# A change to a kernel

A Trainium2 kernel in Tile for eight cores. Each change is traced through the code before it is run; then its result is given, and at the end why.

## The reference

~~~python
import math
import jax, jax.numpy as jnp
from jax import lax
import numpy as np
D_MODEL = 1024
BATCH = 1
SEQ = 512
DEPTH = 2
MLA_HEADS = 8
MLA_Q_LORA = 256
MLA_KV_LORA = 128
MLA_NOPE = 64
MLA_ROPE = 32
MLA_V = 64
MLA_WIDTH = MLA_HEADS * MLA_V
DIFF_HEADS = 4
DIFF_HEAD_DIM = 64
DIFF_WIDTH = DIFF_HEADS * 2 * DIFF_HEAD_DIM
DIFF_ROT = DIFF_HEAD_DIM // 4
ROPE_THETA = 500000.0
Q_BLOCK = 128
DEEPNORM_ALPHA = (2 * DEPTH) ** 0.25
DEEPNORM_BETA = (8 * DEPTH) ** -0.25
LN_EPS = 1e-5
RMS_EPS = 1e-6
IN_SPLITS = (MLA_Q_LORA, MLA_KV_LORA, MLA_ROPE, MLA_WIDTH,
             DIFF_WIDTH, DIFF_WIDTH, DIFF_WIDTH, DIFF_WIDTH, 2 * D_MODEL)
IN_COLS = sum(IN_SPLITS)
kernel_name = "hybrid_mla_diffattn_gated_deepnorm"
def _rms_norm(x, g, eps=RMS_EPS):
    xf = x.astype(jnp.float32)
    y = xf * lax.rsqrt(jnp.mean(xf * xf, axis=-1, keepdims=True) + eps)
    return (y * g.astype(jnp.float32)).astype(x.dtype)
def _layer_norm(x, g, b, eps=LN_EPS):
    xf = x.astype(jnp.float32)
    mu = jnp.mean(xf, axis=-1, keepdims=True)
    var = jnp.mean(jnp.square(xf - mu), axis=-1, keepdims=True)
    y = (xf - mu) * lax.rsqrt(var + eps)
    return (y * g.astype(jnp.float32) + b.astype(jnp.float32)).astype(x.dtype)
def _rotary(x, rot_dim):
    seq = x.shape[1]
    half = rot_dim // 2
    inv_freq = ROPE_THETA ** (-jnp.arange(half, dtype=jnp.float32) / half)
    ang = jnp.arange(seq, dtype=jnp.float32)[:, None] * inv_freq[None, :]
    shape = (seq,) + (1,) * (x.ndim - 3) + (half,)
    cos = jnp.cos(ang).reshape(shape)
    sin = jnp.sin(ang).reshape(shape)
    xr = x[..., :rot_dim].astype(jnp.float32)
    x1, x2 = xr[..., :half], xr[..., half:]
    rot = jnp.concatenate([x1 * cos - x2 * sin, x2 * cos + x1 * sin], axis=-1).astype(x.dtype)
    return jnp.concatenate([rot, x[..., rot_dim:]], axis=-1)
def _split_cols(h):
    parts, start = [], 0
    for size in IN_SPLITS:
        parts.append(h[..., start:start + size])
        start += size
    return parts
def _dense_attention(q, k, v, scale):
    b, h, s, dk = q.shape
    nb = s // Q_BLOCK
    qb = q.reshape(b, h, nb, Q_BLOCK, dk).transpose(2, 0, 1, 3, 4)
    def one_block(q_blk):
        sc = jnp.einsum('bhqd,bhkd->bhqk', q_blk, k, preferred_element_type=jnp.float32) * scale
        p = jax.nn.softmax(sc, axis=-1).astype(v.dtype)
        return jnp.einsum('bhqk,bhkd->bhqd', p, v)
    o = lax.map(one_block, qb)
    return o.transpose(1, 2, 0, 3, 4).reshape(b, h, s, v.shape[-1])
def _differential_attention(q, k, v, lam, scale):
    b, h, two, s, d = q.shape
    nb = s // Q_BLOCK
    qb = q.reshape(b, h, two, nb, Q_BLOCK, d).transpose(3, 0, 1, 2, 4, 5)
    def one_block(q_blk):
        sc = jnp.einsum('bhmqd,bhmkd->bhmqk', q_blk, k, preferred_element_type=jnp.float32) * scale
        p = jax.nn.softmax(sc, axis=-1)
        p_diff = (p[:, :, 0] - lam * p[:, :, 1]).astype(v.dtype)
        return jnp.einsum('bhqk,bhkd->bhqd', p_diff, v)
    o = lax.map(one_block, qb)
    return o.transpose(1, 2, 0, 3, 4).reshape(b, h, s, v.shape[-1])
def setup_float32(seed: int = 0) -> dict:
    key = jax.random.key(0)
    ks = jax.random.split(key, 16)
    f32 = jnp.float32
    def nrm(k, shape, scale):
        return jax.random.normal(k, shape, f32) * scale
    return {
        "x": jax.random.normal(ks[0], (BATCH, SEQ, D_MODEL), f32),
        "w_in": nrm(ks[1], (DEPTH, D_MODEL, IN_COLS), D_MODEL ** -0.5),
        "g_q": 1.0 + nrm(ks[2], (DEPTH, MLA_Q_LORA), 0.02),
        "w_q_up": nrm(ks[3], (DEPTH, MLA_Q_LORA, MLA_HEADS * (MLA_NOPE + MLA_ROPE)), MLA_Q_LORA ** -0.5),
        "g_kv": 1.0 + nrm(ks[4], (DEPTH, MLA_KV_LORA), 0.02),
        "w_kv_up": nrm(ks[5], (DEPTH, MLA_KV_LORA, MLA_HEADS * (MLA_NOPE + MLA_V)), MLA_KV_LORA ** -0.5),
        "diff_lambda": nrm(ks[6], (DEPTH, 4, DIFF_HEAD_DIM), 0.1),
        "g_diff": 1.0 + nrm(ks[7], (DEPTH, 2 * DIFF_HEAD_DIM), 0.02),
        "w_branch_a": nrm(ks[8], (DEPTH, MLA_WIDTH, D_MODEL), MLA_WIDTH ** -0.5),
        "w_branch_b": nrm(ks[9], (DEPTH, DIFF_WIDTH, D_MODEL), DIFF_WIDTH ** -0.5),
        "b_merge": nrm(ks[10], (DEPTH, 2 * D_MODEL), 0.02),
        "w_out": nrm(ks[11], (DEPTH, D_MODEL, D_MODEL), D_MODEL ** -0.5 * DEEPNORM_BETA),
        "ln_gamma": 1.0 + nrm(ks[12], (DEPTH, D_MODEL), 0.02),
        "ln_beta": nrm(ks[13], (DEPTH, D_MODEL), 0.02),
    }
def reference_float32(x, w_in, g_q, w_q_up, g_kv, w_kv_up, diff_lambda, g_diff,
              w_branch_a, w_branch_b, b_merge, w_out, ln_gamma, ln_beta):
    b, s, _ = x.shape
    mla_scale = 1.0 / math.sqrt(MLA_NOPE + MLA_ROPE)
    diff_scale = 1.0 / math.sqrt(DIFF_HEAD_DIM)
    for l in range(DEPTH):
        h = x @ w_in[l]
        c_q, c_kv, k_r, gate_a, q_d, k_d, v_d, gate_b, gates = _split_cols(h)
        q_a = (_rms_norm(c_q, g_q[l]) @ w_q_up[l]).reshape(b, s, MLA_HEADS, MLA_NOPE + MLA_ROPE)
        q_a = jnp.concatenate([q_a[..., :MLA_NOPE], _rotary(q_a[..., MLA_NOPE:], MLA_ROPE)], axis=-1)
        kv = (_rms_norm(c_kv, g_kv[l]) @ w_kv_up[l]).reshape(b, s, MLA_HEADS, MLA_NOPE + MLA_V)
        k_rope = _rotary(k_r, MLA_ROPE)
        k_a = jnp.concatenate(
            [kv[..., :MLA_NOPE], jnp.broadcast_to(k_rope[:, :, None, :], (b, s, MLA_HEADS, MLA_ROPE))], axis=-1)
        v_a = kv[..., MLA_NOPE:]
        o_a = _dense_attention(q_a.transpose(0, 2, 1, 3), k_a.transpose(0, 2, 1, 3),
                               v_a.transpose(0, 2, 1, 3), mla_scale)
        y_a = o_a.transpose(0, 2, 1, 3).reshape(b, s, MLA_WIDTH) * jax.nn.silu(gate_a)
        y_a = y_a @ w_branch_a[l]
        q_b = _rotary(q_d.reshape(b, s, DIFF_HEADS, 2, DIFF_HEAD_DIM), DIFF_ROT)
        k_b = _rotary(k_d.reshape(b, s, DIFF_HEADS, 2, DIFF_HEAD_DIM), DIFF_ROT)
        v_b = v_d.reshape(b, s, DIFF_HEADS, 2 * DIFF_HEAD_DIM)
        lam_init = 0.8 - 0.6 * math.exp(-0.3 * l)
        lp = diff_lambda[l].astype(jnp.float32)
        lam = jnp.exp(jnp.sum(lp[0] * lp[1])) - jnp.exp(jnp.sum(lp[2] * lp[3])) + lam_init
        o_b = _differential_attention(q_b.transpose(0, 2, 3, 1, 4), k_b.transpose(0, 2, 3, 1, 4),
                                      v_b.transpose(0, 2, 1, 3), lam, diff_scale)
        o_b = _rms_norm(o_b, g_diff[l], eps=1e-5) * (1.0 - lam_init)
        y_b = o_b.transpose(0, 2, 1, 3).reshape(b, s, DIFF_WIDTH) * jax.nn.silu(gate_b)
        y_b = y_b @ w_branch_b[l]
        g = jax.nn.sigmoid(gates + b_merge[l])
        merged = g[..., :D_MODEL] * y_a + g[..., D_MODEL:] * y_b
        out = merged @ w_out[l]
        x = _layer_norm(DEEPNORM_ALPHA * x + out, ln_gamma[l], ln_beta[l])
    return x
_drawn_inputs = setup_float32
def setup_float32(seed=0):
    import zlib
    import numpy as np
    out = dict(_drawn_inputs(seed))
    spreads = {}
    factors = {'g_q': 8.0,
     'w_q_up': 3.677,
     'g_kv': 8.0,
     'w_kv_up': 3.32,
     'diff_lambda': 3.052,
     'g_diff': 8.0,
     'w_branch_a': 3.306,
     'b_merge': 8.0}
    for name, (base, spread) in spreads.items():
        noise = np.random.default_rng([zlib.crc32(name.encode()), seed]).standard_normal(out[name].shape)
        drawn = base * np.exp(spread * noise) if base else spread * noise
        out[name] = __import__('jax').numpy.asarray(drawn.astype(out[name].dtype))
    for name, factor in factors.items():
        out[name] = (out[name] * factor).astype(out[name].dtype)
    return out
def setup_inputs():
    return {k: jnp.asarray(v).astype(jnp.bfloat16) for k, v in setup_float32(0).items()}
def reference(**inputs):
    out = reference_float32(**{k: v.astype(jnp.float32) for k, v in inputs.items()})
    return jax.tree.map(lambda v: v.astype(jnp.bfloat16), out)
~~~

## The kernel

This version passes the check below. Parts that the changes do not touch are left out, as marked.

~~~python
import math
import numpy as np
from concourse import mybir
import concourse.bass as bass
from concourse.replica_groups import PhysicalAddress, get_dma_mask_from_physical, logical_to_physical_core_id
BF = mybir.dt.bfloat16
HF = mybir.dt.float16
F32 = mybir.dt.float32
AF = mybir.ActivationFunctionType
ALU = mybir.AluOpType
AX = mybir.AxisListType
ROPE_THETA = 500000.0
ALPHA = 4 ** 0.25
G8 = [list(range(8))]
def input_shard_spec():
    c8 = ("core_a", "core_b", "hbm")
    return {
        "w_q_up": (None, None, c8),
        "w_kv_up": (None, None, c8),
    }
def _angles(half):
    inv = ROPE_THETA ** (-np.arange(half, dtype=np.float32) / np.float32(half))
    return np.arange(512, dtype=np.float32)[:, None] * inv.astype(np.float32)[None, :]
# ... lines 24 to 26 left out
    tm = np.concatenate([cos.T, cos.T, sin.T, sin.T], axis=0) / math.sqrt(96.0)
# ... lines 28 to 49 left out
def place(ops, tiles, pools):
    LAT = {True: 0.08, False: 0.2}
# ... lines 52 to 57 left out
    def tail(n):
        if n not in rank:
            rank[n] = by[n][2] + by[n][8] + max([tail(m) + LAT[by[m][1] == by[n][1]] for m in succ[n]], default=0.0)
        return rank[n]
# ... lines 62 to 97 left out
def kernel(tc, ins, outs):
# ... lines 99 to 111 left out
    with tc.sbuf_pool(name="const", bufs=1) as cp, \
# ... lines 113 to 116 left out
            tc.tile_pool(name="ps_s", bufs=4, space=bass.MemoryType.PSUM) as ps_s, \
            tc.tile_pool(name="ps_t", bufs=2, space=bass.MemoryType.PSUM) as ps_t, \
            tc.tile_pool(name="ps_a", bufs=2, space=bass.MemoryType.PSUM) as ps_a:
        def pS():
            return ps_s.tile([128, 512], F32, name="pS", tag="s")
        def pA():
            return ps_a.tile([128, 512], F32, name="pA", tag="a")
        def pT(dt=HF):
            return ps_t.tile([128, 1024], dt, name="pT", tag="t")
# ... lines 126 to 128 left out
        def ld(out, in_):
            if hold[0]:
                held.append((out, in_))
                return
            i = nc.sync.dma_start(out=out, in_=in_)
            if gate[0] is not None:
                tc.add_manual_dep(i.ins, gate[0].ins.name, mybir.DependencyInfo(mybir.DependencyClass.Sync, mybir.DependencyReason.DATA), reason="load order")
        xall = cp.tile([128, 4, 1024], BF, name="xall")
        idb = cp.tile([128, 128], BF, name="idb")
        wc = wp.tile([128, 8, 512], BF, name="wc")
        nc.gpsimd.memset(wc[:, :, 416:512], 0.0)
        def load_c(l):
            for j in range(2):
                ld(out=wc[:, 4 * j:4 * j + 4, 0:416], in_=w_in[l, j * 512:(j + 1) * 512, 0:416].rearrange("(k p) c -> p k c", p=128))
        def load_mla(l):
            w = wp.tile([128, 2, 96], BF, name=f"wqraw{l}")
            ld(out=w[:], in_=ins["w_q_up"][l, :, :].rearrange("(k p) c -> p k c", p=128))
            wkv = wp.tile([128, 128], BF, name=f"wkv{l}")
            ld(out=wkv[:], in_=ins["w_kv_up"][l, :, :])
            return w, wkv
        wqs = [wp.tile([128, 2, 128], BF, name=f"wq{l}") for l in range(2)]
        def prep_mla(l, after=None):
            w, wq = mraw[l][0], wqs[l]
            m_ = [nc.gpsimd.tensor_copy(out=wq[:, :, 0:96], in_=w[:]),
                  nc.gpsimd.tensor_scalar_mul(out=wq[:, :, 96:112], in0=w[:, :, 80:96], scalar1=-1.0),
                  nc.gpsimd.tensor_copy(out=wq[:, :, 112:128], in_=w[:, :, 64:80])]
            if after is not None:
                for i in m_:
                    tc.add_manual_dep(i.ins, after.ins.name, mybir.DependencyInfo(mybir.DependencyClass.NoSync, mybir.DependencyReason.SCHED_ONLY), reason="order")
        bases = (928, 1440, 1952, 2464)
        def load_d(l, j):
            w = wp.tile([128, 8, 128], BF, name=f"wd{j}", tag=f"wd{j}")
            ld(out=w[:], in_=w_in[l, :, bass.ds(hd * 128 + bases[j], 128)].rearrange("(k p) c -> p k c", p=128))
            return w
        def load_ga(l):
            wga = wp.tile([128, 8, 64], BF, name="wga", tag="wga")
            ld(out=wga[:], in_=w_in[l, :, bass.ds(pid * 64 + 416, 64)].rearrange("(k p) c -> p k c", p=128))
            return wga
        def load_gates(l):
            wg = wp.tile([128, 8, 256], BF, name="wg", tag="wg")
            for j in range(2):
                ld(out=wg[:, 4 * j:4 * j + 4, :], in_=w_in[l, j * 512:(j + 1) * 512, bass.ds(pid * 256 + 2976, 256)].rearrange("(k p) c -> p k c", p=128))
            return wg
        def load_branches(l):
            wbb = wp.tile([128, 4, 1024], BF, name="wbb", tag="wbb")
            for j in range(2):
                ld(out=wbb[:, 2 * j:2 * j + 2, :], in_=ins["w_branch_b"][l, j * 256:(j + 1) * 256, :].rearrange("(h v) c -> v h c", v=128))
            wba = wp.tile([128, 4, 1024], BF, name="wba", tag="wba")
            for j in range(2):
                ld(out=wba[:, 2 * j:2 * j + 2, :], in_=ins["w_branch_a"][l, j * 256:(j + 1) * 256, :].rearrange("(h v) c -> v h c", v=128))
            return wba, wbb
        def load_out(l):
            wo = wp2.tile([128, 8, 1024], BF, name="wo", tag="wo")
            for j in range(4):
                ld(out=wo[:, 2 * j:2 * j + 2, :], in_=ins["w_out"][l, j * 256:(j + 1) * 256, :].rearrange("(k p) c -> p k c", p=128))
            return wo
        load_c(0)
        cs = cp.tile([128, 2, 512], HF, name="cs")
# ... lines 187 to 189 left out
        xo = cp.tile([128, 512], BF, name="xo")
        ld(out=xo[:], in_=ins["x"][0, bass.ds(pid * 64, 64), :].rearrange("t (h c) -> (t h) c", h=2))
        krt = cp.tile([128, 64], F32, name="krt")
        gqk = cp.tile([128, 2, 256], BF, name="gqk")
# ... lines 194 to 200 left out
        hmat = cp.tile([128, 4, 128], HF, name="hmat")
        ld(out=hmat[:], in_=hm_d[:, :, :])
        idh, perm = hmat[:, 0, :], hmat[:, 1, :]
        wd = [None] * 4
        wd[1] = load_d(0, 1)
        wd[0] = load_d(0, 0)
# ... lines 207 to 209 left out
        tm = cp.tile([128, 512], F32, name="tm")
        nc.gpsimd.memset(tm[0:64, :], 1.0 / math.sqrt(96.0))
        ld(out=tm[64:128, :], in_=tm_d[:, :])
        hold[0] = True
        wd[2] = load_d(0, 2)
        wga = load_ga(0)
        wd[3] = load_d(0, 3)
        dl = cp.tile([128, 2, 4, 64], BF, name="dl")
        ld(out=dl[:], in_=ins["diff_lambda"][:, :, :].rearrange("l a d -> (l a d)").partition_broadcast(128))
        gdr = cp.tile([128, 2, 128], BF, name="gdr")
        ld(out=gdr[:], in_=ins["g_diff"][:, :].rearrange("l d -> (l d)").partition_broadcast(128))
        bmr = cp.tile([128, 2, 2], BF, name="bmr")
# ... lines 222 to 226 left out
        pmat = cp.tile([128, 2, 128], HF, name="pmat")
        ld(out=pmat[:], in_=pm_d[:, :, :])
        pair = cp.tile([128, 128], F32, name="pair")
        ld(out=pair[:], in_=pair_d[:, :])
        lng = cp.tile([128, 2, 2, 512], BF, name="lng")
        wo = load_out(0)
        hold[0] = False
        def release(after):
            gate[0] = after
            for o, i in held:
                ld(out=o, in_=i)
            gate[0] = None
        negh = cp.tile([128, 2], F32, name="negh")
        nc.gpsimd.memset(negh[:], -0.5)
        ybs = [cp.tile([128, 8, 64], HF, name=f"ybs{l}") for l in range(2)]
        for l in range(2):
            nc.gpsimd.memset(ybs[l][:], 0.0)
        yhl = [cp.tile([128, 2, 64], HF, name=f"yhl{t}") for t in range(4)]
        for t in range(4):
            nc.gpsimd.memset(yhl[t][:], 0.0)
        wz = cp.tile([128, 512], BF, name="wz")
        nc.vector.memset(wz[:], 0.0)
        og = [cp.tile([128, 8, 256], BF, name=f"og{b}") for b in range(2)]
        for b in range(2):
            nc.vector.memset(og[b][:], 0.0)
        def warm(T, n, w=512):
            for _ in range(n):
                nc.tensor.matmul(T[:, 0:w], lhsT=wz[:, 0:128], rhs=wz[:, 0:w], start=True, stop=True)
        order = tc.manual_schedule(engines={mybir.EngineType.PE, mybir.EngineType.DVE, mybir.EngineType.Activation})
        order.__enter__()
# ... lines 257 to 261 left out
        C = pA()
# ... lines 263 to 265 left out
        xTo0 = cp.tile([128, 8, 64], BF, name="xTo0")
# ... lines 267 to 270 left out
        xT = cp.tile([128, 8, 512], BF, name="xT0", tag="xTbig")
        def x_tr(T, t):
            for k in range(8):
                nc.tensor.transpose(T[:, k * 128:(k + 1) * 128], xall[:, t, k * 128:(k + 1) * 128], idb[:])
        def x_ev(T, t):
            iv = T[:].rearrange("p (k f) -> p k f", k=8)
            (nc.scalar.copy if t in (1, 3) else nc.vector.tensor_copy)(out=xT[:, :, t * 128:(t + 1) * 128], in_=iv)
        def xt_tile():
            return ps_s.tile([128, 1024], BF, name="xt", tag="s")
# ... lines 280 to 284 left out
        def c_mm(lhs, wc, KO, i0, n):
            i = i0
            for k in range(8):
                for h in range(2):
                    nc.tensor.matmul((C, C2)[h][h * 64:(h + 1) * 64, 0:256], lhsT=lhs(k), rhs=wc[:, KO[k], h * 256:(h + 1) * 256], start=i == 0, stop=i == n - 1)
                i += 1
        colls, blocks, arrive = {}, {}, []
        def enter(key, outs_, n):
            blocks[key] = tc.collective(replica_groups=G8, shared_outs=[o[:] for o in outs_], sems=n, stream=key)
            colls[key] = blocks[key].__enter__()
        def close(key):
            blocks[key].__exit__(None, None, None)
        def a2a(dst, src, i):
            cc = colls["y"]
            inc = cc.remote_dma_broadcast_einops(dst, src, remote_sem=cc.sems[i], rearrange="R P S F -> S P R F")
            arrive.append((i, inc, dst))
        KT = [(k % 2) * 4 + k // 2 for k in range(8)]
        KO = list(range(8))
        c_mm(lambda k: xTo0[:, k, :], wc, KT, 0, 8)
        bmh = cp.tile([128, 2, 2], F32, name="bmh")
        cl = cp.tile([128, 256], F32, name="cl")
        nc.vector.memset(cl[64:128, 128:192], 0.0)
        kvc = cp.tile([128, 129], F32, name="kvc")
        nc.vector.memset(kvc[64:128, 128:129], math.sqrt(128e-6))
        ob = [cp.tile([128, 129], F32, name=f"ob{u}") for u in range(2)]
        for u in range(2):
            nc.vector.memset(ob[u][:, 128:129], math.sqrt(128e-5))
        gds = cp.tile([128, 2, 128], F32, name="gds")
        lam_init = [0.8 - 0.6 * math.exp(-0.3 * i) for i in range(2)]
        lpr = cp.tile([128, 2, 2, 64], F32, name="lpr")
        dlv = dl[:].rearrange("p l (a b) d -> p l a b d", b=2)
        nlam = cp.tile([128, 2], F32, name="nlam")
        lsum = cp.tile([128, 4], F32, name="lsum")
        lexp = cp.tile([128, 4], F32, name="lexp")
        late, khi = {}, []
        vd_last = [None]
        def load_ln(l):
            for i, nm in enumerate(("ln_gamma", "ln_beta")):
                for h in range(2):
                    ld(out=lng[h * 64:(h + 1) * 64, l, i, :], in_=ins[nm][l, h * 512:(h + 1) * 512].partition_broadcast(64))
        def late_loads(after):
            gate[0] = after
            late["wba"], late["wbb"] = load_branches(1)
            late["wo"] = load_out(1)
            gate[0] = None
        for l in range(2):
            last = l == 1
            nv = 1 if last else 2
            junk = sp.tile([128, 384], BF, name="junk")
            junkd = sp.tile([128, 129], BF, name="junkd")
            wq_d, wk_d, wv_d, wgb = wd
            wkv = mraw[l][1]
            def X(k, a=0, n=512):
                return xT[:, k, a:a + n] if l == 0 else xT[k // 4][:, k % 4, a:a + n]
            def xq(k, a=0, n=256):
                return (xT[:, k, :] if l == 0 else xT[k // 4][:, k % 4, :])[:, bass.ds(par_t * 256 + a, n)]
            ops = []
            def op(name, eng, dur, deps, fn, rel=0.0, alloc=None, uses=(), lat=0.0):
                ops.append((name, eng, dur, tuple(deps), fn, rel, alloc, tuple(uses), lat))
            PS = {}
            PM = 0.263
            YP = 128
            GD = HF if last else F32
            R = dict(q=6.8, kdb=0.0, qd=3.0, vd=8.4, ga=9.2, gb=10.7, gm=12.5) if l == 0 else dict(q=0.0, kdb=1.5, qd=0.0, vd=2.0, ga=2.0, gb=2.0, gm=2.0)
            qk = sp.tile([128, 768], HF, name="qk")
            qkc = sp.tile([128, 768], HF, name="qkc")
            qks = sp.tile([128, 768], HF, name="qks")
            qkr = sp.tile([128, 768], HF, name="qkr")
            ds = [sp.tile([128, 2], F32, name=f"ds{u}") for u in range(2)]
            rs = [sp.tile([128, 1], F32, name=f"rs{t}") for t in range(4)]
            rr = [sp.tile([128, 1], F32, name=f"rr{t}") for t in range(4)]
            gts = [sp.tile([128, 8, 64], GD, name=f"gts{l}{j}") for j in range(2)]
            gtg = [sp.tile([128, 8, 64], GD, name=f"gtg{l}{j}") for j in range(2)]
            o2 = [sp.tile([128, 128], F32, name=f"o2{u}") for u in range(2)]
            dr = [sp.tile([128, 2], F32, name=f"dr{u}") for u in range(2)]
            obm = [sp.tile([128, 1], F32, name=f"obm{u}") for u in range(2)]
            obr = [sp.tile([128, 1], F32, name=f"obr{u}") for u in range(2)]
            yb = [sp.tile([128, 128], HF, name=f"yb{u}") for u in range(2)]
            gsab = sp.tile([128, 512], F32, name="gsab")
            th = sp.tile([128, 512], F32, name="th")
            VD = sp.tile([128, 4, 128], HF, name="VD")
            V = sp.tile([128, 2, 256], HF, name="V")
            kh = sp.tile([128, 512], HF, name="kh")
            qh = sp.tile([128, 512], HF, name="qh")
            kl = sp.tile([128, 512], HF, name="kl")
            qf = sp.tile([128, 512], F32, name="qf")
            ql = sp.tile([128, 512], HF, name="ql")
            yas = sp.tile([YP, 8, 64], HF, name=f"yas{l}")
            yag = cp.tile([YP, 8, 64], HF, name=f"yag{l}")
            ybg = cp.tile([128, 8, 64], HF, name="ybg", tag="ybg")
            cg = [sp.tile([128, 2, 2, 512], HF, name=f"cg{i}") for i in range(nv)]
            mm_ = nc.tensor.matmul
            qs = bass.ds(par_v * 256, 256)
            ms = [sp.tile([128, 1], F32, name="ms")]
            rstd = sp.tile([128, 1], F32, name="rstd")
            ra = sp.tile([128, 32], F32, name="ra")
            rb = sp.tile([128, 32], F32, name="rb")
            chl = sp.tile([128, 2, 256], HF, name="chl")
            if last:
                nc.vector.memset(chl[64:128, 0, 128:192], 0.0)
            csend = [sp.tile([128, 4, 64], HF, name=f"csend{i}") for i in range(nv)]
            op("csq", "A", 0.45, [], lambda: nc.scalar.activation(out=junk[0:64, 0:257], in_=C[0:64, 0:257], func=AF.Square, scale=1.0 / 16.0, accum_out=ms[0][0:64, :]))
            def f():
                nc.vector.tensor_copy(out=kvc[64:128, 0:128], in_=C2[64:128, 0:128])
                nc.vector.scalar_tensor_tensor(out=junkd[64:128, :], in0=kvc[64:128, :], scalar=1.0 / 128.0, in1=kvc[64:128, :], op0=ALU.mult, op1=ALU.mult, accum_out=ms[0][64:128, :])
            op("ckq", "D", 0.4, [], f)
            pw = []
            cd = chl[:, 0, :] if last else cl
            op("crs", "G", 0.55, ["csq", "ckq"], lambda: pw.append(nc.gpsimd.tensor_tensor(out=rstd[:], in0=ms[0][:], in1=negh[:, 0:1], op=ALU.pow)))
            def f():
                nc.vector.tensor_mul(out=ra[64:128, :], in0=C2[64:128, 128:160], in1=krt[64:128, 0:32])
                nc.vector.tensor_mul(out=rb[64:128, 0:16], in0=C2[64:128, 144:160], in1=krt[64:128, 32:48])
                nc.vector.tensor_mul(out=rb[64:128, 16:32], in0=C2[64:128, 128:144], in1=krt[64:128, 48:64])
                for c in (192, 224):
                    nc.vector.tensor_add(out=cd[64:128, c:c + 32], in0=ra[64:128, :], in1=rb[64:128, :])
            op("ckr", "D", 0.6, ["ckq"], f)
            def f():
                nc.vector.scalar_tensor_tensor(out=cd[0:64, :], in0=C[0:64, 0:256], scalar=rstd[0:64, :], in1=gqk[0:64, l, :], op0=ALU.mult, op1=ALU.mult)
                nc.vector.scalar_tensor_tensor(out=cd[64:128, 0:128], in0=C2[64:128, 0:128], scalar=rstd[64:128, :], in1=gqk[64:128, l, 0:128], op0=ALU.mult, op1=ALU.mult)
                if not last:
                    nc.vector.tensor_copy(out=chl[:, 0, :], in_=cl[:])
            op("ccl0", "D", 0.7 if last else 1.0, ["crs", "ckr"], f)
            if not last:
                op("ccl1", "D", 0.35, ["ccl0"], lambda: nc.vector.tensor_sub(out=chl[:, 1, :], in0=cl[:], in1=chl[:, 0, :]))
            for i in range(nv):
                def f(i=i):
                    for j in range(2):
                        nc.tensor.transpose(PS[f"ct{i}"][:, j * 128:(j + 1) * 128], chl[:, i, j * 128:(j + 1) * 128], idh)
                op(f"ctr{i}", "P", 0.15, [f"ccl{i}"], f, alloc=("t", f"ct{i}"), uses=[f"ct{i}"])
                def f(i=i):
                    cs_i = (nc.vector.tensor_copy if i else nc.scalar.copy)(out=csend[i][:], in_=PS[f"ct{i}"][:, 0:256].rearrange("p (k f) -> p k f", k=4))
                    cc = colls["c"]
                    cinc[i] = (cc.remote_dma_broadcast_einops(cg[i][:].rearrange("p j g (r f) -> p (j g) r f", r=8), csend[i][:], remote_sem=cc.sems[i], repeat="R p k f -> S p k R f"))
                    if len(cinc) < nv:
                        return
                    for j in range(nv):
                        cc.wait_inc(cc.sems[j], cinc[j], acquire=[cg[j][:]])
                    close("c")
                    enter("y", [yag, ybg] + gtg, 4)
                    if l == 0:
                        release(cs_i)
                    else:
                        gate[0] = cs_i
                        late["wg"] = load_gates(1)
                        gate[0] = None
                op(f"cg{i}", "AD"[i], (0.3, 0.25)[i], [f"ctr{i}"], f, uses=[f"ct{i}"], lat=(2.3, 3.4)[i])
            cinc = {}
            cN = f"cg{nv - 1}"
            def kd(k0, k1, t0, t1):
                for k in range(k0, k1):
                    mm_(PS["KD"][:, t0:t1], lhsT=wk_d[:, KO[k], :], rhs=X(k, t0, t1 - t0), start=k == 0, stop=k == 7)
            if l == 0:
                for t in range(1, 4):
                    op(f"xt{t}", "P", 0.5, [f"xt{t - 1}"] if t > 1 else [], lambda t=t: x_tr(PS[f"xt{t}"], t), rel=(0.0, 0.0, 0.5, 1.0)[t], alloc=("s", f"xt{t}", xt_tile), uses=[f"xt{t}"])
                    op(f"xc{t}", "A" if t != 2 else "D", 0.95 if t != 2 else 0.6, [f"xt{t}"] + (["ccl1"] if t == 2 else []), lambda t=t: x_ev(PS[f"xt{t}"], t), uses=[f"xt{t}"])
                op("kw", "P", 0.6, ["xt3"], lambda: warm(PS["KD"], 2), rel=1.5, alloc=("s", "KD"), uses=["KD"])
                op("kda", "P", 4 * PM, ["kw", "xc1"], lambda: kd(0, 8, 0, 256), rel=1.9, uses=["KD"])
                op("kdb", "P", 4 * PM, ["kda", "ctr1", "xc2", "xc3"], lambda: kd(0, 8, 256, 512), uses=["KD"])
            else:
                op("kda", "P", 4 * PM, [], lambda: kd(0, 4, 0, 512), alloc=("s", "KD"), uses=["KD"])
                op("kdb", "P", 4 * PM, ["kda"], lambda: kd(4, 8, 0, 512), rel=R["kdb"], uses=["KD"])
            op("kde", "A", 0.5, ["kdb"], lambda: nc.scalar.copy(out=qk[:, 256:768], in_=PS["KD"][:]), uses=["KD"])
            for h in range(2):
                def f(h=h):
                    for k in range(4 * h, 4 * h + 4):
                        mm_(PS["QD"][:, 0:256], lhsT=wq_d[:, KO[k], :], rhs=xq(k), start=k == 0, stop=k == 7)
                op(("qda", "qd")[h], "P", 2.1 * PM, ["kdb" if l == 0 else "kda"] if h == 0 else ["qda", "kdb"], f, rel=R["qd"] if l == 0 or h == 0 else 1.5, alloc=("s", "QD") if h == 0 else None, uses=["QD"])
            op("qde", "D", 0.35, ["qd"], lambda: nc.vector.tensor_scalar_mul(out=qk[:, 0:256], in0=PS["QD"][:, 0:256], scalar1=0.125), uses=["QD"])
            op("rk", "P", PM, ["kde"], lambda: mm_(PS["RK"][:], lhsT=perm, rhs=qk[:, 256:768], start=True, stop=True), alloc=("s", "RK"), uses=["RK"])
            op("rq", "P", PM / 2, ["qde"], lambda: mm_(PS["RQ"][:, 0:256], lhsT=perm, rhs=qk[:, 0:256], start=True, stop=True), alloc=("s", "RQ"), uses=["RQ"])
            op("kc", "D", 0.35, ["kde"], lambda: nc.vector.tensor_mul(out=qkc[:, 256:768], in0=qk[:, 256:768], in1=cs[:, 0, :]))
            op("qc", "D", 0.2, ["qde"], lambda: nc.vector.tensor_mul(out=qkc[:, 0:256], in0=qk[:, 0:256], in1=cs[:, 0, qs]))
# ... lines 457 to 460 left out
            for t in range(4):
                def f(t=t):
                    for k in range(8):
                        vd_last[0] = mm_(PS["VD"][:, t * 128:(t + 1) * 128], lhsT=X(k, t * 128, 128), rhs=wv_d[:, KO[k], :], start=k == 0, stop=k == 7)
                    if l == 1 and t == 2:
                        late_loads(vd_last[0])
                op(f"vd{t}", "P", 0.53, [f"vd{t - 1}"] if t else ["kdb"], f, rel=R["vd"], alloc=("a", "VD") if t == 0 else None, uses=["VD"])
            op("vde", "A", 0.5, ["vd3"], lambda: nc.scalar.copy(out=VD[:], in_=PS["VD"][:].rearrange("p (t v) -> p t v", t=4)), uses=["VD"])
            for t in range(4):
                def f(t=t):
                    for k in range(8):
                        mm_(PS["G"][:, t * 64:(t + 1) * 64], lhsT=X(k, t * 128, 128), rhs=wga[:, KO[k], :], start=k == 0, stop=k == 7)
                op(f"ga{t}", "P", 0.3, [f"ga{t - 1}"] if t else ["vd0"], f, rel=R["ga"], alloc=("a", "G") if t == 0 else None, uses=["G"])
            for u in range(2):
                def f(u=u):
                    for k in range(8):
                        mm_(PS["G"][:, 256 + u * 128:256 + (u + 1) * 128], lhsT=xq(k, u * 128, 128), rhs=wgb[:, KO[k], :], start=k == 0, stop=k == 7)
                op(f"gb{u}", "P", 0.53, ["ga3" if u == 0 else "gb0"], f, rel=R["gb"], uses=["G"])
            op("gth", "A", 0.5, ["gb1"], lambda: nc.scalar.activation(out=th[:], in_=PS["G"][:], func=AF.Tanh, scale=0.5), uses=["G"])
            op("gs", "D", 0.6, ["gth"], lambda: nc.vector.scalar_tensor_tensor(out=gsab[:], in0=th[:], scalar=1.0, in1=PS["G"][:], op0=ALU.add, op1=ALU.mult), uses=["G"])
            gsb = sp.tile([128, 256], F32, name="gsb")
            def f():
                for u in range(2):
                    nc.gpsimd.tensor_mul(out=gsb[:, u * 128:(u + 1) * 128], in0=gsab[:, 256 + u * 128:256 + (u + 1) * 128], in1=gds[:, l, :])
            op("gsb", "G", 0.85, ["gs"] + (["lam1"] if l == 0 else []), f)
            def soft_ops(n, sdep, rs_ap, out_key, ev):
                st_ = {}
                def f1():
                    st_["nm"] = pp.tile([128, 1], F32, name="nm", tag="nm")
                    nc.vector.reduce_max(st_["nm"][:], PS[n][:], axis=AX.X, negate=True)
                def f2():
                    st_["P"] = pp.tile([128, 512], HF, name="P", tag="P")
                    nc.scalar.activation(out=st_["P"][:], in_=PS[n][:], func=AF.Exp, bias=st_["nm"][:], accum_out=rs_ap)
                def f3():
                    for k in range(4):
                        nc.tensor.transpose(PS["T" + n][:, k * 128:(k + 1) * 128], st_["P"][:, k * 128:(k + 1) * 128], idh)
                def f4():
                    st_["PT"] = pp.tile([128, 4, 128], HF, name="PT", tag="PT")
                    iv = PS["T" + n][:, 0:512].rearrange("p (k f) -> p k f", k=4)
                    if ev == "A":
                        nc.scalar.copy(out=st_["PT"][:], in_=iv)
                    else:
                        nc.vector.tensor_copy(out=st_["PT"][:], in_=iv)
                op("x" + n, "D", 0.6, [sdep], f1, uses=[n])
                op("e" + n, "A", 0.67, ["x" + n], f2, uses=[n])
                op("t" + n, "P", 0.26, ["e" + n], f3, alloc=("t", "T" + n), uses=["T" + n])
                op(out_key, ev, 0.5 if ev == "A" else 0.35, ["t" + n], f4, uses=["T" + n])
                return st_
            sdst = []
            for u in range(2):
                for m in range(2):
                    n = f"S{u}{m}"
                    def f(u=u, m=m, n=n):
                        ml_ = slice(m * 64, (m + 1) * 64)
                        mm_(PS[n][:], lhsT=qkr[ml_, u * 128:(u + 1) * 128], rhs=qkr[ml_, 256:768], start=True, stop=True)
                    op("m" + n, "P", PM, ["ka", "qa"] + (["mS00"] if n != "S00" else []), f, alloc=("s", n), uses=[n])
                    st_ = soft_ops(n, "m" + n, ds[u][:, m:m + 1], "p" + n, "D")
                    def f(u=u, m=m, st_=st_):
                        o = u * 256 + m * 128
                        for k in range(4):
                            mm_(PS[f"OD{u}"][:, o:o + 128], lhsT=st_["PT"][:, k, :], rhs=VD[:, k, :], start=k == 0, stop=k == 3)
                    op(f"v{n}", "P", 0.26, ["p" + n, "vde"] + ([f"v{sdst[-1]}"] if m else ["ga0"]), f, alloc=(("a", "s")[u], f"OD{u}") if not m else None, uses=[f"OD{u}"])
                    sdst.append(n)
            for s in range(nv):
                def f(s=s):
                    for j in range(2):
                        mm_(PS["Q"][:], lhsT=wq[:, j, :], rhs=cg[s][:, j, 0, :], start=s == 0 and j == 0, stop=s == nv - 1 and j == 1)
                op("q" if s == nv - 1 else "q0", "P", 2 * PM, [f"cg{s}", "wqp"] + (["q0"] if s else []), f, rel=R["q"] if s == nv - 1 else 0.0, alloc=("s", "Q") if s == 0 else None, uses=["Q"])
                def f(s=s):
                    mm_(PS["K"][0:64, :], lhsT=wkv[:, 0:64], rhs=cg[s][:, 0, 1, :], start=s == 0, stop=s == nv - 1)
                op("k" if s == nv - 1 else "k0", "P", PM, ["q" if s == nv - 1 else "q0"] + (["k0"] if s else []), f, alloc=("s", "K") if s == 0 else None, uses=["K"])
            def f():
                for t in range(4):
                    for s in range(nv):
                        mm_(PS["VO"][:, t * 64:(t + 1) * 64], lhsT=cg[s][:, 0, 1, t * 128:(t + 1) * 128], rhs=wkv[:, 64:128], start=s == 0, stop=s == nv - 1)
            op("v", "P", 0.3, ["k"], f, alloc=("s", "VO"), uses=["VO"])
            op("khr", "G", 0.6, ["cg0"], lambda: nc.gpsimd.tensor_copy(out=kh[64:128, :], in_=cg[0][64:128, 1, 1, :]))
            if last:
                op("qh", "D", 0.6, ["q"], lambda: nc.vector.tensor_mul(out=qh[:], in0=PS["Q"][:], in1=tm[:]), uses=["Q"])
                op("kh", "A", 0.5, ["k"], lambda: nc.scalar.copy(out=kh[0:64, :], in_=PS["K"][0:64, :]), uses=["K"])
                sdeps = ["qh", "kh", "khr"]
            else:
                op("qf", "D", 0.6, ["q"], lambda: nc.vector.tensor_mul(out=qf[:], in0=PS["Q"][:], in1=tm[:]), uses=["Q"])
                op("qh", "A", 0.5, ["qf"], lambda: nc.scalar.copy(out=qh[:], in_=qf[:]))
                op("kh", "A", 0.5, ["k"], lambda: nc.scalar.copy(out=kh[0:64, :], in_=PS["K"][0:64, :]), uses=["K"])
                op("kl", "D", 0.6, ["kh"], lambda: nc.vector.tensor_sub(out=kl[0:64, :], in0=PS["K"][0:64, :], in1=kh[0:64, :]), uses=["K"])
                op("klr", "G", 0.6, ["khr", cN], lambda: khi.append(nc.gpsimd.tensor_copy(out=kl[64:128, :], in_=cg[1][64:128, 1, 1, :])))
                op("ql", "D", 0.6, ["qh"], lambda: nc.vector.tensor_sub(out=ql[:], in0=qf[:], in1=qh[:]))
                sdeps = ["qh", "kh", "khr", "kl", "klr", "ql"]
            def f():
                nc.scalar.copy(out=V[:, 0, :], in_=PS["VO"][:, 0:256])
            op("vh", "A", 0.27, ["v"], f, uses=["VO"])
            if not last:
                op("vl", "D", 0.35, ["vh"], lambda: nc.vector.tensor_sub(out=V[:, 1, :], in0=PS["VO"][:, 0:256], in1=V[:, 0, :]), uses=["VO"])
            for t in range(4):
                n = f"M{t}"
                def f(t=t, n=n):
                    sl = slice(t * 128, (t + 1) * 128)
                    mm_(PS[n][:], lhsT=qh[:, sl], rhs=kh[:], start=True, stop=last)
                    if not last:
                        mm_(PS[n][:], lhsT=qh[:, sl], rhs=kl[:], start=False, stop=False)
                        mm_(PS[n][:], lhsT=ql[:, sl], rhs=kh[:], start=False, stop=True)
                op("m" + n, "P", PM if last else 3 * PM, sdeps + (["v"] if t == 3 else []), f, alloc=("s", n), uses=[n])
                st_ = soft_ops(n, "m" + n, rs[t][:], "p" + n, "A" if t == 3 else "D")
                def f(t=t, st_=st_):
                    i = 0
                    for k in range(4):
                        for s in range(nv):
                            mm_(PS[f"O{t % 2}"][:, t * 64:(t + 1) * 64], lhsT=st_["PT"][:, k, :], rhs=V[:, s, k * 64:(k + 1) * 64], start=i == 0, stop=i == 4 * nv - 1)
                            i += 1
                op("v" + n, "P", 0.13 * nv, ["p" + n, "vh" if last else "vl"] + ([f"y{t - 2}"] if t > 1 else []), f, alloc=("s", f"O{t}") if t < 2 else None, uses=[f"O{t % 2}"])
                def f(t=t):
                    Ot = PS[f"O{t % 2}"][:, t * 64:(t + 1) * 64]
                    nc.vector.scalar_tensor_tensor(out=yhl[t][:, bass.ds(par_v, 1), :].rearrange("p o v -> p (o v)"), in0=Ot, scalar=rr[t][:], in1=gsab[:, t * 64:(t + 1) * 64], op0=ALU.mult, op1=ALU.mult)
                op(f"r{n}", "D", 0.08, ["e" + n], lambda t=t: nc.vector.reciprocal(rr[t][:], rs[t][:]))
                op(f"y{t}", "D", 0.2, ["v" + n, "gs", f"r{n}"], f, uses=[f"O{t % 2}"])
            for h in range(2):
                def f(h=h):
                    for t in (2 * h, 2 * h + 1):
                        nc.tensor.transpose(PS[f"ya{h}"][0:YP, (t % 2) * 128:(t % 2 + 1) * 128], yhl[t][:].rearrange("p o v -> p (o v)"), idh)
                op(f"yt{h}", "P", 0.14, ["y0", "y1", "pM3"] if h == 0 else ["y2", "y3", "yt0"], f, alloc=("t", f"ya{h}"), uses=[f"ya{h}"])
            op("ye0", "A", 0.27, ["yt0"], lambda: nc.scalar.copy(out=yas[:, 0:4, :], in_=PS["ya0"][0:YP, 0:256].rearrange("p (s f) -> p s f", s=4)), uses=["ya0"])
            def f():
                nc.vector.tensor_copy(out=yas[:, 4:8, :], in_=PS["ya1"][0:YP, 0:256].rearrange("p (s f) -> p s f", s=4))
                a2a(yag[:], yas[:], 0)
            op("ye1", "D", 0.2, ["yt1", "ye0"], f, uses=["ya1"], lat=5.0)
            for u in range(2):
                def f(u=u):
                    nc.vector.reciprocal(dr[u][:], ds[u][:])
                    nc.vector.tensor_scalar_mul(out=dr[u][:, 1:2], in0=dr[u][:, 1:2], scalar1=nlam[:, l:l + 1])
                op(f"dr{u}", "D", 0.25, [f"eS{u}0", f"eS{u}1", "lam"], f)
                op(f"o2{u}", "A", 0.26, [f"dr{u}", f"vS{u}1"], lambda u=u: nc.scalar.activation(out=o2[u][:], in_=PS[f"OD{u}"][:, u * 256 + 128:u * 256 + 256], func=AF.Copy, scale=dr[u][:, 1:2]), uses=[f"OD{u}"])
                op(f"ob{u}", "D", 0.27, [f"o2{u}"], lambda u=u: nc.vector.scalar_tensor_tensor(out=ob[u][:, 0:128], in0=PS[f"OD{u}"][:, u * 256:u * 256 + 128], scalar=dr[u][:, 0:1], in1=o2[u][:], op0=ALU.mult, op1=ALU.add), uses=[f"OD{u}"])
                op(f"oq{u}", "A", 0.3, [f"ob{u}"], lambda u=u: nc.scalar.activation(out=junk[:, 0:129], in_=ob[u][:], func=AF.Square, scale=1.0 / math.sqrt(128.0), accum_out=obm[u][:]))
                def f(u=u):
                    nc.gpsimd.tensor_tensor(out=obr[u][:], in0=obm[u][:], in1=negh[:, 0:1], op=ALU.pow)
                op(f"or{u}", "G", 0.55, [f"oq{u}"], f)
                op(f"yb{u}", "D", 0.27, [f"or{u}", "gsb"], lambda u=u: nc.vector.scalar_tensor_tensor(out=yb[u][:], in0=ob[u][:, 0:128], scalar=obr[u][:], in1=gsb[:, u * 128:(u + 1) * 128], op0=ALU.mult, op1=ALU.mult))
            def f():
                for u in range(2):
                    nc.tensor.transpose(PS["yb"][:, u * 128:(u + 1) * 128], yb[u][:], idh)
            op("ybt", "P", 0.14, ["yb0", "yb1"], f, alloc=("t", "yb"), uses=["yb"])
            def f():
                ye = nc.scalar.copy(out=ybs[l][:, bass.ds(par_s * 4, 4), :], in_=PS["yb"][:, 0:256].rearrange("p (s f) -> p s f", s=4))
                a2a(ybg[:], ybs[l][:], 1)
                if l == 1:
                    gate[0] = ye
                    load_ln(1)
                    gate[0] = None
            op("ybe", "A", 0.3, ["ybt"], f, uses=["yb"], lat=4.0)
            for j in range(2):
                for q_ in range(8):
                    def f(j=j, q_=q_):
                        for k in (q_,):
                            mm_(PS[f"GM{j}"][:], lhsT=(late["wg"] if last else wg)[:, KO[k], j * 128:(j + 1) * 128], rhs=X(k), start=k == 0, stop=k == 7)
                    prev = [f"gm{j}{q_ - 1}"] if q_ else (["yt1", "gm07"] if j else ["k"])
                    op(f"gm{j}{q_}", "P", PM, prev, f, rel=R["gm"], alloc=("s", f"GM{j}") if q_ == 0 else None, uses=[f"GM{j}"])
                def f(j=j):
                    nc.scalar.activation(out=gts[j][:], in_=PS[f"GM{j}"][:].rearrange("p (s f) -> p s f", s=8), func=AF.Tanh, scale=0.5, bias=bmh[:, l, j:j + 1])
                    a2a(gtg[j][:], gts[j][:], 2 + j)
                op(f"gt{j}", "A", 0.57, [f"gm{j}7"] + (["lam1"] if l == 0 else []), f, uses=[f"GM{j}"], lat=0.0 if j == 0 else 2.0)
            wq = wqs[l]
            if l == 0:
                op("wqp", "G", 0.7, ["crs"], lambda: prep_mla(0, pw[0]), rel=4.5)
                def f():
                    for i in range(2):
                        m_ = nc.gpsimd.tensor_mul(out=lpr[:, i], in0=dlv[:, i, :, 0, :], in1=dlv[:, i, :, 1, :])
                        tc.add_manual_dep(m_.ins, khi[0].ins.name, mybir.DependencyInfo(mybir.DependencyClass.NoSync, mybir.DependencyReason.SCHED_ONLY), reason="order")
                op("lam0", "G", 0.8, ["klr"], f, rel=17.0)
                def f():
                    m_ = nc.gpsimd.tensor_scalar_mul(out=bmh[:], in0=bmr[:], scalar1=0.5)
                    tc.add_manual_dep(m_.ins, khi[0].ins.name, mybir.DependencyInfo(mybir.DependencyClass.NoSync, mybir.DependencyReason.SCHED_ONLY), reason="order")
                    prep_mla(1, khi[0])
                    for i in range(2):
                        m_ = nc.gpsimd.tensor_scalar_mul(out=gds[:, i, :], in0=gdr[:, i, :], scalar1=1.0 - lam_init[i])
                        tc.add_manual_dep(m_.ins, khi[0].ins.name, mybir.DependencyInfo(mybir.DependencyClass.NoSync, mybir.DependencyReason.SCHED_ONLY), reason="order")
                op("lam1", "G", 2.0, ["lam0"], f)
                def f():
                    nc.vector.reduce_sum(lsum[:], lpr[:].rearrange("p l a d -> p (l a) d"), axis=AX.X)
                    nc.scalar.activation(out=lexp[:], in_=lsum[:], func=AF.Exp)
                    for i in range(2):
                        nc.vector.tensor_sub(out=nlam[:, i:i + 1], in0=lexp[:, 2 * i + 1:2 * i + 2], in1=lexp[:, 2 * i:2 * i + 1])
                        nc.vector.tensor_scalar_add(out=nlam[:, i:i + 1], in0=nlam[:, i:i + 1], scalar1=-lam_init[i])
                op("lam", "D", 1.0, ["lam0"], f)
            else:
                op("wqp", "G", 0.0, [], lambda: None)
                op("lam", "D", 0.0, [], lambda: None)
            enter("c", cg, nv)
            place(ops, PS, {"s": (pS, 4), "t": (pT, 2), "a": (pA, 2)})
            for i, inc, dst in sorted(arrive, key=lambda a: (a[0] + 1) % 3):
                colls["y"].wait_inc(colls["y"].sems[i], inc, acquire=[dst])
            arrive.clear()
            close("y")
            if last:
                enter("o", og, 2)
            else:
                xT = [cp.tile([128, 4, 512], HF, name=f"xT1{b}") for b in range(2)]
# ... lines 658 to 660 left out
            SPLIT = 384
            OUT = [pA(), pA()]
            cols = [slice(0, SPLIT), slice(SPLIT, 512)]
            wid = [SPLIT, 512 - SPLIT]
            for b in range(2):
                o_ = OUT[b][:, 0:wid[b]]
                if l == 0:
                    nc.tensor.matmul(o_, lhsT=pmat[:, 0, :], rhs=xo[:, cols[b]], start=True, stop=False)
                    nc.tensor.matmul(o_, lhsT=pmat[:, 1, :], rhs=xo[:, cols[b]], start=False, stop=False)
                else:
                    nc.tensor.matmul(o_, lhsT=hmat[:, 2, :], rhs=x1h[:, cols[b]], start=True, stop=False)
                    nc.tensor.matmul(o_, lhsT=hmat[:, 2, :], rhs=x1l[:, cols[b]], start=False, stop=False)
                    nc.tensor.matmul(o_, lhsT=hmat[:, 3, :], rhs=x1h[:, cols[b]], start=False, stop=False)
            mb = sp.tile([128, 2, 4, 64], F32, name="mb")
            ma = sp.tile([128, 2, 4, 64], F32, name="ma")
            mh = [sp.tile([128, 4, 64], HF, name=f"mh{b}") for b in range(2)]
            ZA = [None, None]
            yap = sp.tile([128, 4, 64], HF, name="yap")
            ybo = sp.tile([128, 4, 64], HF, name="ybo")
            ZB = [pS(), pS()]
# ... lines 681 to 695 left out
            if l == 0:
                gate[0] = za_i
                load_c(1)
                wd1 = [None] * 4
                wd1[1] = load_d(1, 1)
                load_ln(0)
                wd1[0] = load_d(1, 0)
                wga1 = load_ga(1)
                gate[0] = None
            for b in range(2):
                zv = [z[b][:, 0:256].rearrange("p (d f) -> p d f", d=4) for z in (ZA, ZB)]
# ... lines 707 to 709 left out
            def out_mm(b, o):
                for r in range(4):
                    for h in range(2):
                        c0 = h * 512 + (SPLIT if b else 0)
                        nc.tensor.matmul(OUT[b][h * 64:(h + 1) * 64, 0:wid[b]], lhsT=mh[o][:, r, :], rhs=wo[:, 2 * r + o, c0:c0 + wid[b]], start=False, stop=o == 1 and r == 3)
            out_mm(0, 0)
            out_mm(1, 0)
            SP = pS()
            W = pS()
            for b in range(2):
                out_mm(b, 1)
            sm = [sp.tile([128, 1], F32, name=f"sm{b}") for b in range(2)]
            sq = [sp.tile([128, 1], F32, name=f"sq{b}") for b in range(2)]
# ... lines 723 to 728 left out
            warm(W, 2, 256)
            nc.tensor.matmul(SP[:, 1:2], lhsT=pair[:], rhs=sq[0][:], start=True, stop=False)
            nc.tensor.matmul(SP[:, 0:1], lhsT=pair[:], rhs=sm[1][:], start=False, stop=False)
            nc.tensor.matmul(SP[:, 1:2], lhsT=pair[:], rhs=sq[1][:], start=False, stop=False)
            nc.tensor.matmul(SP[:, 0:1], lhsT=pair[:], rhs=sm[0][:], start=False, stop=True)
            mu = sp.tile([128, 1], F32, name="mu")
            mu2 = sp.tile([128, 1], F32, name="mu2")
            var = sp.tile([128, 1], F32, name="var")
            nc.vector.tensor_copy(out=mu[:], in_=SP[:, 0:1])
            nc.vector.tensor_mul(out=mu2[:], in0=mu[:], in1=mu[:])
            nc.vector.scalar_tensor_tensor(out=var[:], in0=SP[:, 1:2], scalar=16e-5, in1=mu2[:], op0=ALU.add, op1=ALU.subtract)
            warm(W, 0 if last else 7)
            rst = sp.tile([128, 1], F32, name="rst")
            nc.gpsimd.tensor_tensor(out=rst[:], in0=var[:], in1=negh[:, 0:1], op=ALU.pow)
            zc = sp.tile([128, 512], F32, name="zc")
# ... lines 744 to 746 left out
            if last:
                xf = [sp.tile([128, 256], BF, name=f"xf{b}") for b in range(2)]
                for b, hs in enumerate(halves):
                    nc.vector.scalar_tensor_tensor(out=xf[b][:], in0=zc[:, hs], scalar=rst[:], in1=lng[:, l, 1, hs], op0=ALU.mult, op1=ALU.add)
                order.__exit__(None, None, None)
                cc = colls["o"]
                for arm in tc.SwitchCoreId([mybir.EngineType.Pool], n=128):
# ... lines 754 to 769 left out
            else:
                x1h = cp.tile([128, 512], HF, name="x1h")
                x1l = cp.tile([128, 512], HF, name="x1l")
                xTl = [cp.tile([128, 4, 64], HF, name=f"xTl{b}") for b in range(2)]
                xTh = [cp.tile([128, 4, 64], HF, name=f"xTh{b}") for b in range(2)]
# ... lines 775 to 789 left out
                C = pA()
                C2 = pA()
                nc.vector.memset(C[0:64, 256:257], 16e-3)
                KO = KT
# ... lines 794 to 805 left out
~~~

## The check

Each version is built for the chip and then run in the instruction-level simulator with its race detector on. The run must end, and the outputs must be finite and agree with the reference within bounds. A version can fail by a data race, a semaphore race, a deadlock, NaN or inf, wrong values, a read of memory that it has not written, or a refusal by the build. The simulator fills memory that was never written with NaN and refuses most reads of bytes that still belong to an earlier tile. Tile gives a tile its slot at its first write; tiles of one tag take their slots in the order in which the code first writes them, while other ready work may be reordered; a deadlock over slots is found when the kernel is built.

## Change 1, to the kernel above

~~~diff
--- before.py
+++ after.py
@@ -540,13 +540,11 @@
                 op("kh", "A", 0.5, ["k"], lambda: nc.scalar.copy(out=kh[0:64, :], in_=PS["K"][0:64, :]), uses=["K"])
                 sdeps = ["qh", "kh", "khr"]
             else:
-                op("qf", "D", 0.6, ["q"], lambda: nc.vector.tensor_mul(out=qf[:], in0=PS["Q"][:], in1=tm[:]), uses=["Q"])
-                op("qh", "A", 0.5, ["qf"], lambda: nc.scalar.copy(out=qh[:], in_=qf[:]))
+                op("qh", "D", 0.6, ["q"], lambda: nc.vector.tensor_mul(out=qh[:], in0=PS["Q"][:], in1=tm[:]), uses=["Q"])
                 op("kh", "A", 0.5, ["k"], lambda: nc.scalar.copy(out=kh[0:64, :], in_=PS["K"][0:64, :]), uses=["K"])
                 op("kl", "D", 0.6, ["kh"], lambda: nc.vector.tensor_sub(out=kl[0:64, :], in0=PS["K"][0:64, :], in1=kh[0:64, :]), uses=["K"])
                 op("klr", "G", 0.6, ["khr", cN], lambda: khi.append(nc.gpsimd.tensor_copy(out=kl[64:128, :], in_=cg[1][64:128, 1, 1, :])))
-                op("ql", "D", 0.6, ["qh"], lambda: nc.vector.tensor_sub(out=ql[:], in0=qf[:], in1=qh[:]))
-                sdeps = ["qh", "kh", "khr", "kl", "klr", "ql"]
+                sdeps = ["qh", "kh", "khr", "kl", "klr"]
             def f():
                 nc.scalar.copy(out=V[:, 0, :], in_=PS["VO"][:, 0:256])
             op("vh", "A", 0.27, ["v"], f, uses=["VO"])
@@ -558,9 +556,8 @@
                     sl = slice(t * 128, (t + 1) * 128)
                     mm_(PS[n][:], lhsT=qh[:, sl], rhs=kh[:], start=True, stop=last)
                     if not last:
-                        mm_(PS[n][:], lhsT=qh[:, sl], rhs=kl[:], start=False, stop=False)
-                        mm_(PS[n][:], lhsT=ql[:, sl], rhs=kh[:], start=False, stop=True)
-                op("m" + n, "P", PM if last else 3 * PM, sdeps + (["v"] if t == 3 else []), f, alloc=("s", n), uses=[n])
+                        mm_(PS[n][:], lhsT=qh[:, sl], rhs=kl[:], start=False, stop=True)
+                op("m" + n, "P", PM if last else 2 * PM, sdeps + (["v"] if t == 3 else []), f, alloc=("s", n), uses=[n])
                 st_ = soft_ops(n, "m" + n, rs[t][:], "p" + n, "A" if t == 3 else "D")
                 def f(t=t, st_=st_):
                     i = 0
~~~

### Trace

1. The diff, in order.
   - Hunk 1: layer 0's `qf` (F32) and the ACT `qh` copy become one VectorE multiply writing `qh` (HF). It reads `PS["Q"]` (tag "s") and `tm`. Op `ql` goes, and "ql" leaves `sdeps`.
   - Hunk 2: the third matmul, `lhsT=ql`, goes. `stop=True` moves to the `kl` matmul, and the declared duration becomes 2*PM. It touches the four M banks (tag "s").
   - `qf` and `ql` are still declared.

2. Operand legality. `tensor_mul(out=qh[:], in0=PS["Q"][:], in1=tm[:])` has one PSUM input and one SBUF input, with output [128,512] fp16 in SBUF. The Trainium skill allows VectorE at most one PSUM tensor input, and this has one. The `last` branch prints the same instruction for layer 1.

3. Does anything still read `qf` or `ql`? The printed readers were `qh`, `ql` and the third matmul, all gone. The tiles are now never written in layer 0. Slots come at first write, so these declarations hold none, as in layer 1, where both are already unwritten.

4. Are waits lost? M0 reads `qh`, `kh` and `kl`. `sdeps` keeps "qh", "kh", "khr", "kl", "klr", covering both halves of `kh` and `kl`: rows 0:64 from K, rows 64:128 from `cg`. Tile also tracks the tile dependencies. The Q bank's last reader was `qf` on VectorE and is now `qh` on VectorE, with `uses=["Q"]` kept.

5. Accumulation group, layer 0.
   - t=0: `qh[:,0:128]`·`kh` with start=True, stop=False, then ·`kl` with start=False, stop=True.
   - t=2 covers 256:384 and t=3 covers 384:512, the latter also waiting on "v".
   - Each output is 512 fp32, one 2 KiB bank, opened once and closed once. Layer 1 still issues one matmul with `stop=last` True.

6. Could the new order deadlock over "s" slots? `place` is partly left out. No allocation is added or moved by the diff, and the dependency chain only gets shorter (q→qh instead of q→qf→qh→ql). No printed line forms a cycle: `kl` still needs only "kh", and `khi` is still filled by `klr` before `lam0`.

7. What did `ql` carry? The old sum was qh·kh + qh·kl + ql·kh, so q was represented to about 22 bits. The new sum is fp16(q)·(kh+kl). Is q's fp16 rounding, about 2e-4 relative rms, visible in the scores?
   - Magnitudes from `factors`: the `g_q` factor 8 times the `w_q_up` factor 3.677 gives q std near 29. `g_kv` 8 times 3.32 gives nope-k std near 27.
   - Score std is about 29·27·√64/√96, near 640. Rounding q moves a score by roughly 0.13, and a difference of two by 0.18.

8. Who feels 0.18? With 512 keys the gap between the top two scores averages near 180, so most rows are one-hot and unaffected. About 1.7 % of (row, head) pairs have a gap below 3, some 70 of 4096, with weights changing by up to about 0.04. One head of eight then errs by a few percent, so such a token's y_a errs near 1 %. `w_branch_a` is scaled by 3.306, so y_a dominates the layer's output.

9. Does layer 1 damp or amplify it? Its scores have the same spread, so a 1 % error in x moves score differences by about 6 to 9. Affected tokens serve both as queries and as keys for other rows. An estimate gives a few tens of (row, head) pairs changing their winning key, each altering a large part of that token's output.

10. Layer 1 itself uses bare fp16 q and k; does that show layer 0 can? Not directly. Layer 1's error of a few tenths in a score goes only to the final output, with no second sharp softmax after it. Layer 0's keeping two parts for `chl`, `kh`/`kl` and `V` fits this sensitivity. Keeping `kl` does not help: q's rounding is a separate term of the same size as the one `kl` corrects.

11. No NaN path: q/√96 is near 3, far inside fp16, and the row maximum is still subtracted before Exp.

12. Weighing. Ordering, banks, waits and operands close in steps 2 to 6. What stays open is precision: a finite error in layer 0's scores, amplified by layer 1. The bound is not printed, so a loose one could admit it. The forecast is wrong values.

Verdict before the run: it gives wrong values (chance of passing: 33 in 100).

### Result

The version gave wrong values.

~~~text
AssertionError: relative error 8.156897e-02 > 2e-2
assert 0.08156896974585003 < 0.02
~~~

## Why change 1 failed

Another version passed the same check. Against the failing version (the hunks that bear on the fault; one other is left out):

~~~diff
--- before.py
+++ after.py
@@ -540,15 +541,17 @@
                 op("kh", "A", 0.5, ["k"], lambda: nc.scalar.copy(out=kh[0:64, :], in_=PS["K"][0:64, :]), uses=["K"])
                 sdeps = ["qh", "kh", "khr"]
             else:
-                op("qh", "D", 0.6, ["q"], lambda: nc.vector.tensor_mul(out=qh[:], in0=PS["Q"][:], in1=tm[:]), uses=["Q"])
+                op("qf", "D", 0.6, ["q"], lambda: nc.vector.tensor_mul(out=qf[:], in0=PS["Q"][:], in1=tm[:]), uses=["Q"])
+                op("qh", "A", 0.5, ["qf"], lambda: nc.scalar.copy(out=qh[:], in_=qf[:]))
                 op("kh", "A", 0.5, ["k"], lambda: nc.scalar.copy(out=kh[0:64, :], in_=PS["K"][0:64, :]), uses=["K"])
                 op("kl", "D", 0.6, ["kh"], lambda: nc.vector.tensor_sub(out=kl[0:64, :], in0=PS["K"][0:64, :], in1=kh[0:64, :]), uses=["K"])
                 op("klr", "G", 0.6, ["khr", cN], lambda: khi.append(nc.gpsimd.tensor_copy(out=kl[64:128, :], in_=cg[1][64:128, 1, 1, :])))
-                sdeps = ["qh", "kh", "khr", "kl", "klr"]
+                op("ql", "D", 0.6, ["qh"], lambda: nc.vector.tensor_sub(out=ql[:], in0=qf[:], in1=qh[:]))
+                sdeps = ["qh", "kh", "khr", "kl", "klr", "ql"]
             def f():
                 nc.scalar.copy(out=V[:, 0, :], in_=PS["VO"][:, 0:256])
             op("vh", "A", 0.27, ["v"], f, uses=["VO"])
-            if not last:
+            if 0:
                 op("vl", "D", 0.35, ["vh"], lambda: nc.vector.tensor_sub(out=V[:, 1, :], in0=PS["VO"][:, 0:256], in1=V[:, 0, :]), uses=["VO"])
             for t in range(4):
                 n = f"M{t}"
@@ -556,16 +559,17 @@
                     sl = slice(t * 128, (t + 1) * 128)
                     mm_(PS[n][:], lhsT=qh[:, sl], rhs=kh[:], start=True, stop=last)
                     if not last:
-                        mm_(PS[n][:], lhsT=qh[:, sl], rhs=kl[:], start=False, stop=True)
-                op("m" + n, "P", PM if last else 2 * PM, sdeps + (["v"] if t == 3 else []), f, alloc=("s", n), uses=[n])
+                        mm_(PS[n][:], lhsT=qh[:, sl], rhs=kl[:], start=False, stop=False)
+                        mm_(PS[n][:], lhsT=ql[:, sl], rhs=kh[:], start=False, stop=True)
+                op("m" + n, "P", PM if last else 3 * PM, sdeps + (["v"] if t == 3 else []), f, alloc=("s", n), uses=[n])
                 st_ = soft_ops(n, "m" + n, rs[t][:], "p" + n, "A" if t == 3 else "D")
                 def f(t=t, st_=st_):
                     i = 0
                     for k in range(4):
-                        for s in range(nv):
-                            mm_(PS[f"O{t % 2}"][:, t * 64:(t + 1) * 64], lhsT=st_["PT"][:, k, :], rhs=V[:, s, k * 64:(k + 1) * 64], start=i == 0, stop=i == 4 * nv - 1)
+                        for s in range(nw):
+                            mm_(PS[f"O{t % 2}"][:, t * 64:(t + 1) * 64], lhsT=st_["PT"][:, k, :], rhs=V[:, s, k * 64:(k + 1) * 64], start=i == 0, stop=i == 4 * nw - 1)
                             i += 1
-                op("v" + n, "P", 0.13 * nv, ["p" + n, "vh" if last else "vl"] + ([f"y{t - 2}"] if t > 1 else []), f, alloc=("s", f"O{t}") if t < 2 else None, uses=[f"O{t % 2}"])
+                op("v" + n, "P", 0.13, ["p" + n, "vh"] + ([f"y{t - 2}"] if t > 1 else []), f, alloc=("s", f"O{t}") if t < 2 else None, uses=[f"O{t % 2}"])
                 def f(t=t):
                     Ot = PS[f"O{t % 2}"][:, t * 64:(t + 1) * 64]
                     nc.vector.scalar_tensor_tensor(out=yhl[t][:, bass.ds(par_v, 1), :].rearrange("p o v -> p (o v)"), in0=Ot, scalar=rr[t][:], in1=gsab[:, t * 64:(t + 1) * 64], op0=ALU.mult, op1=ALU.mult)
~~~

The message reports a finite error: relative error 8.156897e-02 against a bound of 2e-2. In layer 0 the change writes `qh` as `nc.vector.tensor_mul(out=qh[:], in0=PS["Q"][:], in1=tm[:])`, so the fp32 product is rounded to fp16. It also drops `mm_(PS[n][:], lhsT=ql[:, sl], rhs=kh[:], ...)`, which added the rounding remainder back. The scores become fp16(q)·(kh+kl). The `factors` on `g_q`, `w_q_up`, `g_kv` and `w_kv_up` make these scores hundreds wide, so a relative rounding near 2e-4 shifts a score by tenths before `AF.Exp`. Rows with close leading scores get wrong weights. Layer 1's equally sharp softmax then likely amplifies the wrong x; no run separates the two layers' shares.

The repair restores `qf`, the ACT copy, `ql`, its place in `sdeps` and the third matmul. That cures the loss. The same version drops V's low part and still passes, so the rounding of V, which enters only after layer 0's softmax, is tolerable.

The rule comes from the code: fp16 operands feed a softmax over scores hundreds wide. A chip would be harmed too, since the rounding is in the tile's declared dtype and not in a checker rule.

The trace in hindsight. Step 7 decided it, by naming the lost term ql·kh and sizing the score shift from `factors`; steps 8 and 9 carried it to the output by estimate. Its figures recount: 8·3.677 = 29.4, 8·3.32 = 26.6, 29·27·8/9.8 near 640. Steps 8 and 9 rest on guessed distributions (gap near 180, some 70 pairs, a few tens of flips) that no run shows. The result settles the open doubt of step 12: the bound is 2e-2, and the error is about four times that. Step 10's grouping of `V` with `kh`/`kl` as evidence of sensitivity is weaker than it looked, because the passing version does without V's second part.

To carry over. When a change drops the low half of a split fp16 operand ahead of a softmax, compute the score spread from the input scales and multiply it by the fp16 rounding: an absolute score error of tenths can matter where a second sharp softmax comes after it, while the same rounding after the softmax may not.
